# A change to a kernel

A Trainium2 kernel in Tile. Each change is traced through the code before it is run; then its result is given, and at the end why.

## The inputs

From the reference program:

~~~python
D_MODEL = 1024
BATCH = 1
SEQ = 1024
DEPTH = 1
DEC_BATCH = 8
DEC_SEQ = 8
PAST_LEN = 8192
PAGE_SIZE = 128
N_META = 16
D_CONV = D_MODEL
D_POOL = D_MODEL
CONV_WIDTH = 31
POOL_WINDOWS = (2, 4, 8, 16)
N_POOL_GROUPS = len(POOL_WINDOWS)
POOL_GROUP = D_POOL // N_POOL_GROUPS
POOL_MAX = max(POOL_WINDOWS)
CONV_BUF = CONV_WIDTH - 1
POOL_BUF = POOL_MAX - 1
RMS_EPS = 1e-6
LN_EPS = 1e-5
SPLITS = (D_CONV, D_CONV, D_CONV, D_POOL, D_POOL, D_MODEL, D_MODEL)
D_IN = sum(SPLITS)
kernel_name = "gated_conformer_conv_multiscale_pool_decoder_step"
_drawn_inputs = setup_inputs
def setup_inputs(seed: int = 0) -> dict:
    key = jax.random.key(seed)
    ks = jax.random.split(key, 20)
    f32 = jnp.float32
    nrm = lambda k, s, sc: jax.random.normal(k, s, f32) * sc
    return {
        'x_prompt': nrm(ks[0], (BATCH, SEQ, D_MODEL), 1.0),
        'x_sample': nrm(ks[1], (DEC_BATCH, DEC_SEQ, D_MODEL), 1.0),
        'state_conv': nrm(ks[2], (DEPTH, DEC_BATCH, CONV_BUF, D_CONV), 0.5),
        'state_pool': nrm(ks[3], (DEPTH, DEC_BATCH, POOL_BUF, D_POOL), 1.0),
        'meta_tokens': nrm(ks[4], (N_META, D_MODEL), 1.0),
        'norm_g': 1.0 + nrm(ks[5], (DEPTH, D_MODEL), 0.1),
        'w_in': nrm(ks[6], (DEPTH, D_MODEL, D_IN), D_MODEL ** -0.5),
        'conv_w': nrm(ks[7], (DEPTH, CONV_WIDTH, D_CONV), CONV_WIDTH ** -0.5),
        'conv_b': nrm(ks[8], (DEPTH, D_CONV), 0.01),
        'ln_g': 1.0 + nrm(ks[9], (DEPTH, D_CONV), 0.1),
        'ln_b': nrm(ks[10], (DEPTH, D_CONV), 0.01),
        'w_conv_out': nrm(ks[11], (DEPTH, D_CONV, D_MODEL), D_CONV ** -0.5),
        'w_pool_mix': nrm(ks[12], (DEPTH, N_POOL_GROUPS, POOL_GROUP, POOL_GROUP), POOL_GROUP ** -0.5),
        'pool_scale': 1.0 + nrm(ks[13], (DEPTH, D_POOL), 0.1),
        'w_pool_out': nrm(ks[14], (DEPTH, D_POOL, D_MODEL), D_POOL ** -0.5),
        'w_out': nrm(ks[15], (DEPTH, D_MODEL, D_MODEL), D_MODEL ** -0.5),
        'final_g': 1.0 + nrm(ks[16], (D_MODEL,), 0.1),
    }
def setup_inputs(seed=0):
    import zlib
    import numpy as np
    out = dict(_drawn_inputs(seed))
    spreads = {}
    factors = {'conv_b': 8.0, 'ln_b': 30.904}
    for name, (base, spread) in spreads.items():
        noise = np.random.default_rng([zlib.crc32(name.encode()), seed]).standard_normal(out[name].shape)
        drawn = base * np.exp(spread * noise) if base else spread * noise
        out[name] = __import__('jax').numpy.asarray(drawn.astype(out[name].dtype))
    for name, factor in factors.items():
        out[name] = (out[name] * factor).astype(out[name].dtype)
    return out
~~~

## The kernel

This version passes the check below. Parts that the changes do not touch are left out, as marked.

~~~python
from collections import deque
from contextlib import ExitStack
import concourse.bass as bass
import concourse.tile as tile
from concourse import mybir
from concourse._compat import with_exitstack
F32 = mybir.dt.float32
F32R = mybir.dt.float32r
AF = mybir.ActivationFunctionType
ALU = mybir.AluOpType
AX = mybir.AxisListType
P = 128
D = 1024
NK = D // P
NQ = NK // 2
META = 16
SEQ = 1024
TP = META + SEQ
DB, DS = 8, 8
TS = DB * DS
TALL = TP + TS
N1 = TALL // 3
T2 = TALL - META
CW = 31
CB = CW - 1
PB = 15
HM, HP, HS = META // 2, SEQ // 2, TS // 2
HT = HM + HP + HS
H2 = HP + HS
UNITS1 = ((0, HT // 2), (HT // 2, HT))
UNITS2 = ((HM, HM + H2 // 2), (HM + H2 // 2, HT))
UNITS3 = ((0, H2 // 2), (H2 // 2, H2))
ES = CB + DS
PS = PB + DS
# ... lines 35 to 44 stand in the diff
ON_DVE = ("q4",)
def t_op(n):
    return 0.22 + n / 960
VG, GG, SG, PG, PSG, GAG, GBG = (8 * i for i in range(7))
OFF_NG, OFF_CB, OFF_LG, OFF_LB, OFF_PS, OFF_CW = 0, 8, 16, 24, 32, 40
NPAR = 40 + NK * CW
@with_exitstack
def hybrid_trunk_kernel(
    ctx: ExitStack,
    tc: tile.TileContext,
    xT: bass.AP,
    xres: bass.AP,
    sconv: bass.AP,
    spool: bass.AP,
# ... lines 59 to 61 left out
    w_in: bass.AP,
    w_co: bass.AP,
    w_mix: bass.AP,
# ... lines 65 to 70 left out
    o_cs: bass.AP,
    o_ps: bass.AP,
):
    nc = tc.nc
    act, dve, pe, pool, sp = nc.scalar, nc.vector, nc.tensor, nc.gpsimd, nc.sync
    const = ctx.enter_context(tc.tile_pool(name="const", bufs=1))
    wp = ctx.enter_context(tc.tile_pool(name="wp", bufs=1))
    sl = ctx.enter_context(tc.tile_pool(name="sl", bufs=NSLOT))
    sm = ctx.enter_context(tc.tile_pool(name="sm", bufs=2))
    dram = ctx.enter_context(tc.tile_pool(name="dram", bufs=1, space=bass.MemoryType.DRAM))
    ps2 = ctx.enter_context(tc.tile_pool(name="ps2", bufs=4, space=bass.MemoryType.PSUM))
    def slot(name, shape=(T2,), dt=F32):
        return sl.tile([P, *shape], dt, tag="slot", name=name, bufs=NSLOT)
    def bank2(name):
# ... lines 85 to 91 stand in the diff
    def col(off, i):
        return pv[:, off + i : off + i + 1]
    def split(dst_h, dst_l, src):
        act.copy(dst_h, src)
        dve.tensor_tensor(dst_l, src, dst_h.bitcast(F32), ALU.subtract)
    def split_dma(dst_h, dst_l, src):
        act.copy(dst_h, src)
        act.mul(dst_l, dst_h.bitcast(F32), -1.0)
        pool.dma_start(out=dst_l, in_=src, accum_op=ALU.add)
    def half_raw(name):
        return wp.tile([P, NQ, P], F32, tag="ws", name=name, bufs=NWS)
    def op_tile(name, shape):
        return wp.tile([P, *shape], F32R, tag="wop", name=name, bufs=NOP)
    def half(name, n=HT, dt=F32):
        return wp.tile([P, n], dt, tag="z", name=name, bufs=NZ, padded_shape=[P, HT])
    def half2(name, n):
        return half(name, n).rearrange("p (a b) -> p a b", a=2)
    def v3(ap, n):
        return ap.rearrange("p (a b) -> p a b", b=n)
    def gemm(out, w, xs, units, ks, first, last):
        for k in ks:
            for i, (a, b) in enumerate(((0, 0), (0, 1), (1, 0))):
                for u, (lo, hi) in enumerate(units):
                    pe.matmul(
                        out[:, u, : hi - lo],
                        w(k, a),
                        xs(k, b)[:, lo:hi],
                        start=first and k == ks[0] and i == 0,
                        stop=last and k == ks[-1] and i == 2,
                        skip_group_check=True,
                    )
    due = []
    clock = {"pe": 0.0, "dve": 0.0, "step": 0}
    def defer(steps, run):
        due.append((clock["step"] + steps, run))
    def step(us):
        clock["step"] += 1
        clock["pe"] += us
        for x in [x for x in due if x[0] <= clock["step"]]:
            due.remove(x)
            x[1]()
    def refine(r, a, t):
        dve.tensor_tensor(t, r, r, ALU.mult)
# ... lines 135 to 142 stand in the diff
            for u in range(2):
                c = slice(u * n // 2, (u + 1) * n // 2)
                for i in range(2):
                    pe.matmul(ps[:, u, : n // 2], ones, hl[i][:, half, c], start=(i == 0), stop=(i == 1))
            act.copy(v3(out[:, half], n // 2), ps[:, :, : n // 2])
        return out
    def inv_root(a, n, eps, name):
        r, t = slot(f"ir_{name}", (2, n)), slot(f"it_{name}", (2, n))
        dve.tensor_scalar(t, a, eps, None, ALU.add)
        act.activation(r, t, AF.Ln)
        act.activation(r, r, AF.Exp, scale=-0.5)
        act.activation(t, r, AF.Square)
        dve.scalar_tensor_tensor(t, a, eps, t, ALU.add, ALU.mult)
        dve.tensor_scalar(t, t, -0.5, 1.5, ALU.mult, ALU.add)
        dve.tensor_tensor(r, r, t, ALU.mult)
        return r
    xs = [slot(f"x{k}", (2, HT)) for k in range(NK)]
    xg = [[slot(f"xg{h}{k}", (2, HT), F32R) for k in range(NK)] for h in range(2)]
    def scale_x(k, h, c):
        src = xs[k][:, h, c]
        hi, lo = xg[h][k][:, 0, c], xg[h][k][:, 1, c]
        act.mul(hi, src, col(OFF_NG, k))
        dve.scalar_tensor_tensor(lo, src, col(OFF_NG, k), hi.bitcast(F32), ALU.mult, ALU.subtract)
    warm = bank2("warm")
    for _ in range(WARM):
        pe.matmul(warm[:, 0, :P], ones32, ones32, start=True, stop=True)
    NF = 4
    d_raw = dram.tile([NK, P, 2, HT], F32, name="d_raw")
    w_raw = [[half_raw(f"raw_p{i}{b}") for b in range(2)] for i in range(NX)]
    ws = []
    for i in range(NX):
        ws.append([op_tile(f"w{s}_p{i}", (NK, P)) if i < 3 else slot(f"w{s}_p{i}", (NK, P), F32R) for s in "hl"])
# ... lines 175 to 180 left out
        sp.dma_start(out=raw_part(i, lo, hi), in_=w_in[PG + i][:, lo:hi])
# ... lines 182 to 184 left out
        sp.dma_start(out=xs[k][:, h, c], in_=xT[k, :, h * HT + c.start : h * HT + c.stop])
    for lo, hi in cuts:
# ... lines 187 to 196 left out
        for lo in (0, NQ):
# ... lines 198 to 200 left out
    def keep_raw(j, h, ps):
        z = half(f"rawp{j}{h}")
        act.copy(v3(z, HT // 2), ps[:, :, : HT // 2])
        act.dma_start(out=d_raw[j][:, h], in_=z)
# ... lines 205 to 215 left out
    outs = [bank2(f"pp{i}0") for i in range(NF)]
    for lo, hi in cuts:
# ... lines 218 to 228 left out
    for i in range(NF, NX):
        for lo in (0, NQ):
            split_first(i, lo, lo + NQ)
    for k in range(NK):
        scale_x(k, 1, full)
    def squares(ks):
        for k in ks:
            if k == 0:
                act.activation(xsum, xs[0], AF.Square)
            else:
                sq = slot(f"xsq{k}", (2, HT))
                act.activation(sq, xs[k], AF.Square)
                dve.tensor_tensor(xsum, xsum, sq, ALU.add)
    squares((0, 1))
    for i in range(NF):
        keep_raw(i, 0, outs[i])
    for i in range(NF, NX):
        ps = bank2(f"pp{i}0")
        plain(ps, ws[i], 0, every)
        outs.append(ps)
    squares((2, 3, 4, 5, 6, 7))
    for i in range(NF, NX):
        keep_raw(i, 0, outs[i])
    def plain1(i):
        outs[i] = bank2(f"pp{i}1")
        plain(outs[i], ws[i], 1, every)
    plain1(0)
    xtot = totals(xsum, HT, "x")
    rms = inv_root(xtot, HT, RMS_EPS, "x")
    keep_raw(0, 1, outs[0])
    hx = [[], []]
    def split_x(h, ks, how):
        for k in ks:
# ... lines 262 to 283 stand in the diff
    def push(group, soon=False):
        todo.insert(1 if soon and todo else len(todo), deque(group))
    def fill(until=None):
        while todo and (until is None or clock["dve"] < until):
            if not todo[0]:
                todo.popleft()
                continue
            cost, run = todo[0].popleft()
            clock["dve"] += cost
            run()
    class Block:
        def __init__(self, src, name):
            self.name, self.src = name, src
        def load(self):
            self.raw = [half_raw(f"raw{b}_{self.name}") for b in range(2)]
            for b in range(2):
                sp.dma_start(out=self.raw[b], in_=self.src[:, b * NQ : (b + 1) * NQ])
        def split(self, how=split_dma):
            self.op = []
            for b in range(2):
                o = op_tile(f"w{b}_{self.name}", (2, NQ, P))
                how(o[:, 0], o[:, 1], self.raw[b])
                self.op.append(o)
        def __call__(self, k, s):
            return self.op[k // NQ][:, s, k % NQ]
    class Weights:
        def __init__(self, src, name):
            self.name = name
            a, b, c, d = (x[:, i * NQ : (i + 1) * NQ] for x in src for i in range(2))
            self.src = {"a": ("a", a), "q3": ("c", c), "q2": ("d", d), "b": ("b", b)}
            self.raw, self.op = {}, {}
        def load(self, what):
            if what in self.src:
                key, src = self.src[what]
                self.raw[key] = half_raw(f"{key}_{self.name}")
                sp.dma_start(out=self.raw[key], in_=src)
        def sum(self, what):
# ... lines 321 to 325 left out
        def split(self, what):
            o = op_tile(f"wo{what}_{self.name}", (2, NQ, P))
            if what in ON_DVE:
                split(o[:, 0], o[:, 1], self.raw[what])
                spend(512)
            else:
                split_dma(o[:, 0], o[:, 1], self.raw[what])
            self.op[what] = o
    queue = []
    def prepare(t):
        for lead, f in (
            (LEAD_LOAD, Weights.load),
            (LEAD_SUM, Weights.sum),
            (LEAD_SPLIT, Weights.split),
# ... lines 340 to 343 left out
    def product(out, w, t, units, first, last):
        prepare(clock["t"])
        gemm(out, lambda k, s: w[:, s, k], lambda k, s: t[k][:, s], units, tuple(range(NQ)), first, last)
        clock["t"] += 1
        step(T_PRODUCT)
    def seven(w, units, put):
        n = units[0][1] - units[0][0]
        name = w.name
        def product_of(out, what, t, first, last):
            product(out, w.op.pop(what), t_ops[t], units, first, last)
        def keep(what):
            z = half2(f"{what}_{name}", 2 * n)
            act.copy(z, x[:, :, :n])
            return z
# ... lines 358 to 369 stand in the diff
        fill(clock["pe"])
        product_of(y, "b", "21", False, True)
        put(0, 0, y[:, :, :n])
        fill(clock["pe"])
        product_of(x, "q1", "T1", False, False)
        c4 = keep("c4")
        fill(clock["pe"])
        yield
        fill(clock["pe"] - t_op(2 * n))
        dve.scalar_tensor_tensor(c4, v[:, :, :n], -1.0, c4, ALU.mult, ALU.subtract)
        spend(2 * n)
        product_of(x, "q4", "22", False, True)
        put(0, 1, x[:, :, :n])
        yield
        fill(clock["pe"])
        product_of(v, "d", "T4", False, True)
        put(1, 1, c4)
        yield
        dve.scalar_tensor_tensor(c2, v[:, :, :n], -1.0, c2, ALU.mult, ALU.subtract)
# ... lines 389 to 398 stand in the diff
    def parts4(z):
        return z[:, :HM], z[:, HM : HM + HP], v3(z[:, HM + HP :], DS)
    lraw = {}
    def pool_load(j):
        if j < NK:
# ... lines 404 to 409 stand in the diff
        def start():
# ... lines 411 to 417 stand in the diff
                    e[:, META + h * HP : META + (h + 1) * HP],
                    es[:, h * DB // 2 : (h + 1) * DB // 2, PB:],
                )
                for o, r, f in zip(dst, parts4(lraw[j][h]), parts4(rms[:, h])):
                    if j < NX:
# ... lines 423 to 430 stand in the diff
            cur[2] = slot(f"pw{j}_{d}", (TP,))
            cur[3] = st.tile([P, DB, PS], F32, tag="pws", name=f"pws{j}_{d}")
            dve.tensor_tensor(cur[2][:, lo:], s[:, lo:], s[:, lo - d : TP - d], ALU.add)
# ... lines 434 to 475 stand in the diff
            Conv.more()
        @staticmethod
        def more():
            for x in chunks:
                if len(Conv.fetched) < 2 and not hasattr(x, "e"):
                    Conv.fetched.append(x)
                    x.fetch()
# ... lines 483 to 495 stand in the diff
            s = v3(self.e[:, META + k : TP + k], HP)
            if k == 0:
                self.c = slot(f"c{i}", (2, H2))
            c = self.c[:, :, :HP]
            if k == 0:
                dve.tensor_scalar(c, s, wk, col(OFF_CB, i), ALU.mult, ALU.add)
            else:
                dve.scalar_tensor_tensor(c, s, wk, c, ALU.mult, ALU.add)
        def sample(self, b):
            i = self.i
            wk = pv[:, OFF_CW + i * CW : OFF_CW + (i + 1) * CW].unsqueeze(1).to_broadcast([P, DS, CW])
            tap = half(f"tap{i}{b}", 2 * DS * CW).rearrange("p (b t k) -> p b t k", b=2, t=DS)
            for b2 in range(2):
                src = self.es[:, b + b2, : DS + CW - 1]
                win = bass.AP(src.tensor, src.offset, [src.ap[0], [1, DS], [1, CW]])
                dve.tensor_tensor(tap[:, b2], win, wk, ALU.mult)
            cs = self.c[:, :, HP:]
            o = cs[:, b // 4, b % 4 * DS : (b % 4 + 2) * DS]
            dve.tensor_reduce(o, tap.rearrange("p b t k -> p (b t) k"), AX.X, ALU.add)
            if b == DB - 2:
                dve.tensor_scalar(cs, cs, col(OFF_CB, i), None, ALU.add)
# ... lines 517 to 531 stand in the diff
            z = half(f"zp{i}{h}")
            act.copy(v3(z, HT // 2), ps)
            act.dma_start(out=d_raw[i][:, h], in_=z)
        elif kind == "g":
# ... lines 536 to 556 stand in the diff
        s3, s1, s2, s4 = (half(f"ts{i}{k}") for i in (3, 1, 2, 4))
        dve.tensor_tensor(s3, xb[:, 1], xa[:, 1], ALU.subtract)
        dve.tensor_tensor(s1, xa[:, 0], xa[:, 1], ALU.subtract)
        dve.scalar_tensor_tensor(s2, s1, -1.0, xb[:, 1], ALU.mult, ALU.subtract)
        dve.scalar_tensor_tensor(s4, s2, -1.0, xb[:, 0], ALU.mult, ALU.subtract)
        spend(HT, 4)
        for name, src in (("T3", s3), ("T2", s2), ("T1", s1), ("T4", s4)):
            t = slot(f"t{name}{k}", (2, HT), F32R)
# ... lines 565 to 571 stand in the diff
    }
    pairs = []
    for name in ORDER.split():
        for r1, r2, name, units, put in steps[name[0]](int(name[1])):
            w = Weights((r1, r2), name)
            pairs.append((w, seven(w, units, put)))
    queue.append((pairs[0][0], "a"))
    for n, (w, _) in enumerate(pairs):
        queue += [(w, x) for x in ("q3", "q2", "b", "q1")]
        if n + 1 < len(pairs):
            queue.append((pairs[n + 1][0], "a"))
        queue += [(w, x) for x in ("q4", "d")]
    def of_half(t):
        return v3(t, H2 // 2)
    def fetch_half(src, h, name):
        t = half(f"{name}{h}", H2)
        sp.dma_start(out=t, in_=src[:, h])
        return t
    def gemm_half(name, w, xs, h, nk):
        ps = bank2(f"{name}{h}")
        gemm(ps, w, lambda k, s: xs[k][h][:, s], UNITS3, tuple(range(nk)), True, True)
        return ps[:, :, : H2 // 2]
    def operand(name, src, how):
# ... lines 595 to 615 stand in the diff
    for n, (kind, i) in enumerate(blocks):
        left = len(blocks) - n
# ... lines 618 to 624 stand in the diff
            for t in range(-LEAD_LOAD, -LEAD_SPLIT):
                prepare(t)
        for h in (0, 1) if left > 1 else (1, 0):
            ps = bank2(f"p{kind}{i}{h}")
# ... lines 629 to 636 stand in the diff
                if h:
                    make_t(2, split)
                    make_t(3, split)
            if left > 1:
                fill(clock["pe"])
        if kind == "p":
            push(pool_work(i), soon=False)
# ... lines 644 to 744 stand in the diff
    def load_merge(d):
        ltb[d] = [fetch_half(d_tb[d], h, f"ltb{d}") for h in range(2)]
        lga[d] = [fetch_half(d_sga[d], h, f"lga{d}") for h in range(2)]
    def load_wo(k, tiles):
        wo[k] = []
        for n in range(2):
            raw = half_raw(f"rawo{k}{n}").rearrange("p a b -> p (a b)")
            sp.dma_start(out=raw, in_=w_out[k][:, n * 512 : (n + 1) * 512])
            t = tiles(n)
            split(t[0], t[1], raw)
            wo[k].append(t)
    def wo_op(k):
        def tiles(n):
            o = op_tile(f"wo{k}{n}", (2, 512))
            return o[:, 0], o[:, 1]
        return tiles
    def wo_slot(k):
        def tiles(n):
            o = slot(f"wo{k}{n}", (2, 512), F32R)
            return o[:, 0], o[:, 1]
        return tiles
    def wo_ws(k):
        def tiles(n):
            return [
                wp.tile([P, 512], F32R, tag="ws", name=f"wo{k}{n}{s}", bufs=NWS) for s in "hl"
            ]
        return tiles
    load_merge(0)
    for d in range(NK):
        if d + 1 < NK:
            load_merge(d + 1)
# ... lines 776 to 782 stand in the diff
            load_wo(1, wo_op(1))
        mx.append([])
        for h in range(2):
            ps = gemm_half(f"pco{d}", co[d], cx, h, NK)
            ga = lga[d][h]
            dve.tensor_tensor(of_half(ga), ps, of_half(ga), ALU.mult)
            dve.tensor_tensor(ga, ga, ltb[d][h], ALU.add)
            mx[d].append(operand(f"mx{d}{h}", ga, split))
            step(6.0)
            if d == 7 and h == 0:
                for k in range(2, 6):
                    load_wo(k, wo_slot(k))
    for k in range(6, NK):
        load_wo(k, wo_slot(k))
    fgb = slot("fgb", (D,))
    sp.dma_start(out=fgb, in_=fg.to_broadcast([P, D]))
    def finish(xr, halves_, dst, name):
# ... lines 800 to 802 left out
        sq = slot(f"sq{name}", (D,))
        for ns, add in halves_:
            add()
            c = slice(ns[0] * 512, ns[-1] * 512 + 512)
            act.activation(sq[:rows, c], xr[:, c], AF.Square, accum_out=a1 if ns[0] else a0)
            if ns[0] == 0:
                dve.tensor_scalar(a, a0, 1.0 / D, RMS_EPS, ALU.mult, ALU.add)
            else:
                dve.scalar_tensor_tensor(a, a1, 1.0 / D, a, ALU.mult, ALU.add)
            dve.tensor_tensor(xr[:, c], xr[:, c], fgb[:rows, c], ALU.mult)
# ... lines 813 to 830 left out
    def prompt_tile(i, parts_):
        lo = i % 4 * P
        xr = slot(f"xr{i}", (D,))
        sp.dma_start(out=xr, in_=xres[i * P : i * P + P])
        h, l = (lambda k, s=s: mx[k][i // 4][:, s, lo : lo + P] for s in range(2))
        def part(ns):
            def add():
                ps = bank2(f"pwo{i}_{ns[0]}")
                project(ps, ((h, 0), (h, 1), (l, 0)), ns)
                c = slice(ns[0] * 512, ns[-1] * 512 + 512)
                dve.tensor_tensor(v3(xr[:, c], 512), ps[:, : len(ns)], v3(xr[:, c], 512), ALU.add)
            return ns, add
# ... lines 843 to 849 left out
    def sample_tile():
        xr = slot("xrs", (D,))
        sp.dma_start(out=xr[:TS], in_=xres[SEQ:])
        low = slot("low", (D,))
        hl = lambda k: both[:, k * P : (k + 1) * P]
        def add():
            ps = bank2("pwos")
# ... lines 857 to 867 left out
def kernel(**inputs):
# ... lines 869 to 914 left out
    for name in _INS:
        a = data[name]
        arrays[f"in_{name}"] = a
        args.append(nc.dram_tensor(f"in_{name}", a.shape, mybir.dt.from_np(a.dtype), kind="ExternalInput").ap())
    for i, shape in enumerate(_OUTS):
        args.append(nc.dram_tensor(f"out_{i}", shape, F32, kind="ExternalOutput").ap())
# ... lines 921 to 932 left out
~~~

## The check

Each version is built for the chip and then run in the instruction-level simulator with its race detector on. The run must end, and the outputs must be finite and agree with the reference within bounds. A version can fail by a data race, a semaphore race, a deadlock, NaN or inf, wrong values, a read of memory that it has not written, or a refusal by the build. The simulator fills memory that was never written with NaN and refuses most reads of bytes that still belong to an earlier tile. Tile gives a tile its slot at its first write; tiles of one tag take their slots in the order in which the code first writes them, while other ready work may be reordered; a deadlock over slots is found when the kernel is built.

## Change 1, to the kernel above

~~~diff
--- before.py
+++ after.py
@@ -35,10 +35,10 @@
 WINDOWS = (2, 4, 8, 16)
 RMS_EPS = 1e-6
 LN_EPS = 1e-5
-NSLOT, NWS, NOP, NZ = 35, 10, 6, 8
+NSLOT, NWS, NOP, NZ = 34, 10, 6, 11
 WARM = 8
 NX = 6
-BLOCKS = "p6 p7 " + " ".join(f"g{i} v{i}" for i in range(8))
+BLOCKS = "g0 v0 p6 p7 " + " ".join(f"g{i} v{i}" for i in range(1, 8))
 ORDER = "q0 q1 q2 q3 b0 b1 b2 b3 a0 a1 a2 a3 s0 s1 s2 s3"
 LEAD_LOAD, LEAD_SUM, LEAD_SPLIT = 8, 5, 4
 T_PRODUCT = 3.0
@@ -85,7 +85,7 @@
         return ps2.tile([P, 2, 512], F32, tag="bank2", name=name, bufs=4)
     ctx.enter_context(tc.manual_schedule(engines={e.engine for e in (act, dve, pe, pool, sp)}))
     pv = const.tile([P, NPAR], F32, name="pv")
-    ones32 = const.tile([P, P], F32, name="ones32")
+    ones32 = slot("ones32", (P,))
     ones = const.tile([P, P], F32R, name="ones")
     pool.memset(ones32, 1.0 / D)
     pool.tensor_copy(ones, ones32)
@@ -135,8 +135,12 @@
         dve.scalar_tensor_tensor(t, t, -0.5, a, ALU.mult, ALU.mult)
         dve.scalar_tensor_tensor(r, t, 1.5, r, ALU.add, ALU.mult)
     def totals(s, n, name):
+        return total_products(total_parts(s, n, name), n, name)
+    def total_parts(s, n, name):
         hl = [slot(f"sum{x}_{name}", (2, n), F32R) for x in "hl"]
         split(hl[0], hl[1], s)
+        return hl
+    def total_products(hl, n, name):
         out = slot(f"total_{name}", (2, n))
         for half in range(2):
             ps = bank2(f"pt{half}_{name}")
@@ -262,22 +266,26 @@
             t = slot(f"hx{h}{k}", (2, HT), F32R)
             how(t[:, 0], t[:, 1], xs[k][:, h])
             hx[h].append(t)
-    for k in range(NK):
-        dve.scalar_tensor_tensor(xs[k], xs[k], col(OFF_NG, k), rms, ALU.mult, ALU.mult)
-        split_x(0, (k,), split)
+    def norm_x(ks):
+        for k in ks:
+            dve.scalar_tensor_tensor(xs[k], xs[k], col(OFF_NG, k), rms, ALU.mult, ALU.mult)
+            split_x(0, (k,), split)
     plain1(1)
+    keep_raw(1, 1, outs[1])
     plain1(2)
-    keep_raw(1, 1, outs[1])
+    norm_x((0,))
+    keep_raw(2, 1, outs[2])
+    norm_x((1, 2, 3))
+    plain1(3)
+    keep_raw(3, 1, outs[3])
+    norm_x((4, 5, 6))
+    plain1(4)
+    keep_raw(4, 1, outs[4])
+    norm_x((7,))
     split_x(1, (0, 1), split)
-    plain1(3)
-    keep_raw(2, 1, outs[2])
-    split_x(1, (2, 3), split)
-    plain1(4)
-    keep_raw(3, 1, outs[3])
-    split_x(1, (4, 5), split)
     plain1(5)
-    keep_raw(4, 1, outs[4])
-    split_x(1, (6, 7), split)
+    keep_raw(5, 1, outs[5])
+    split_x(1, (2, 3, 4, 5, 6, 7), split)
     todo = deque()
     def spend(n, count=1):
         clock["dve"] += count * t_op(n)
@@ -358,12 +366,11 @@
         x = bank2(f"px_{name}")
         product_of(x, "a", "11", True, False)
         yield
-        y = bank2(f"py_{name}")
-        act.copy(y[:, :, :n], x[:, :, :n])
-        yield
         v = bank2(f"pv_{name}")
         product_of(v, "q3", "T3", True, False)
         yield
+        y = bank2(f"py_{name}")
+        act.copy(y[:, :, :n], x[:, :, :n])
         fill(clock["pe"])
         product_of(x, "q2", "T2", False, False)
         c2 = keep("c2")
@@ -389,10 +396,9 @@
         spend(2 * n)
         put(1, 0, c2)
         fill(clock["pe"])
-    d_gate, d_sga, d_sgb, d_sa, d_c, d_tb = (
-        dram.tile([NK, P, 2, H2], F32, name=f"d_{x}") for x in ("gate", "sga", "sgb", "sa", "c", "tb")
+    d_pool, d_q, d_sga, d_sgb, d_sa, d_c, d_tb = (
+        dram.tile([NK, P, 2, H2], F32, name=f"d_{x}") for x in ("pool", "q", "sga", "sgb", "sa", "c", "tb")
     )
-    d_pool = dram.tile([NK, P, 2, 2, H2], F32, name="d_pool")
     st = ctx.enter_context(tc.tile_pool(name="st", bufs=2))
     def parts(z):
         return z[:, :HM], z[:, HM : HM + HP], z[:, HM + HP :]
@@ -404,6 +410,8 @@
             lraw[j] = [half(f"lraw{j}{h}") for h in range(2)]
             for h in range(2):
                 sp.dma_start(out=lraw[j][h], in_=d_raw[j][:, h])
+            lraw[j].append(st.tile([P, DB, PB], F32, tag="pst", name=f"pst{j}", bufs=3))
+            sp.dma_start(out=lraw[j][2], in_=spool[j])
     def pool_work(j):
         w = WINDOWS[j // 2]
         cur = []
@@ -411,7 +419,7 @@
             e = slot(f"pe{j}", (TP,))
             es = st.tile([P, DB, PS], F32, tag="pes", name=f"pes{j}", bufs=2)
             cur.extend((e, es, e, es))
-            sp.dma_start(out=es[:, :, :PB], in_=spool[j])
+            stage = lraw[j][2]
             for h in range(2):
                 dst = (
                     e[:, h * HM : (h + 1) * HM],
@@ -423,8 +431,10 @@
                         dve.tensor_tensor(o, r, f, ALU.mult)
                     else:
                         dve.tensor_copy(o, r)
+            pool.tensor_copy(es[:, :, :PB], stage)
+            pool.tensor_copy(stage, es[:, :, DS:])
             defer(2, lambda: sp.dma_start(out=o_pp[j], in_=e[:, TP - PB : TP]))
-            defer(2, lambda: sp.dma_start(out=o_ps[j], in_=es[:, :, DS:]))
+            defer(1, lambda: sp.dma_start(out=o_ps[j], in_=stage))
         def window(d):
             lo = 2 * d - 1
             s, ss = cur[2:]
@@ -434,42 +444,57 @@
             dve.tensor_tensor(cur[3][:, :, lo:], ss[:, :, lo:], ss[:, :, lo - d : PS - d], ALU.add)
         def last():
             e, es, s, ss = cur
-            dve.scalar_tensor_tensor(s[:, META:], s[:, META:], 1.0 / w, e[:, META:], ALU.mult, ALU.subtract)
-            dve.scalar_tensor_tensor(ss[:, :, PB:], ss[:, :, PB:], 1.0 / w, es[:, :, PB:], ALU.mult, ALU.subtract)
-        def out(h):
-            s, ss = cur[2:]
-            o = slot(f"poolop{j}{h}", (2, H2), F32R)
-            b = slice(h * DB // 2, (h + 1) * DB // 2)
-            split_dma(o[:, 0, :HP], o[:, 1, :HP], s[:, META + h * HP : META + (h + 1) * HP])
-            split(v3(o[:, 0, HP:], DS), v3(o[:, 1, HP:], DS), ss[:, b, PB:])
-            defer(3, lambda: sp.dma_start(out=d_pool[j][:, h], in_=o.bitcast(F32)))
+            o = slot(f"pool{j}", (2, H2))
+            dve.scalar_tensor_tensor(
+                o[:, :, :HP], v3(s[:, META:], HP), 1.0 / w, v3(e[:, META:], HP), ALU.mult, ALU.subtract
+            )
+            for h in range(2):
+                c = slice(h * DB // 2, (h + 1) * DB // 2)
+                dve.scalar_tensor_tensor(
+                    v3(o[:, h, HP:], DS), ss[:, c, PB:], 1.0 / w, es[:, c, PB:], ALU.mult, ALU.subtract
+                )
+            defer(1, lambda: sp.dma_start(out=d_pool[j], in_=o))
         work = [(0.0, lambda: pool_load(j + 1)), (2 * (t_op(HP) + 0.5), start)]
         d = 1
         while d < w:
             work.append((t_op(TP) + t_op(DB * PS), lambda d=d: window(d)))
             d *= 2
         work.append((t_op(SEQ) + t_op(TS), last))
-        for h in range(2):
-            work.append((0.25, lambda h=h: out(h)))
         return work
     def flat(z):
         return z.rearrange("p a b -> p (a b)")
-    def gate_pair(i, base, name, func, dst):
+    def gate_pair(i, base, name, func, dst, keep=None, n=H2):
         def put(b, h, z):
             o = z
             if not b:
-                o = half2(f"z{name}{i}{b}{h}", H2)
+                o = half2(f"z{name}{i}{b}{h}", n)
             act.activation(o, z, func)
-            act.dma_start(out=dst[2 * i + b][:, h], in_=flat(o))
-        return [(w_in[base + 2 * i], w_in[base + 2 * i + 1], f"{name}{i}", UNITS2, put)]
+            if keep is None:
+                act.dma_start(out=dst[2 * i + b][:, h], in_=flat(o))
+            else:
+                keep[2 * i + b, h] = flat(o)
+        return [(w_in[base + 2 * i], w_in[base + 2 * i + 1], f"{name}{i}", UNITS2 if n == H2 else UNITS1, put)]
+    glu_gate, pool_gate = {}, {}
+    def value_pair(i):
+        def put(b, h, z):
+            glu(2 * i + b, h, glu_gate.pop((2 * i + b, h)), z)
+            if (b, h) in ((0, 1), (1, 0)):
+                Conv(2 * i + b)
+        return [(w_in[VG + 2 * i], w_in[VG + 2 * i + 1], f"v{i}", UNITS1, put)]
     csum = []
-    d_e = dram.tile([NK, P, TP], F32, name="d_e")
+    d_e = dram.tile([NK, P, CB + TP], F32, name="d_e")
     d_es = dram.tile([NK, P, DB, DS], F32, name="d_es")
+    zeros = const.tile([P, CB], F32, name="zeros")
+    pool.memset(zeros, 0.0)
+    for i in range(NK):
+        sp.dma_start(out=d_e[i][:, :CB], in_=zeros)
     class Conv:
-        fetched = []
+        fetched, keep = [], False
         def __init__(self, i):
             self.i = i
             work = [(t_op(SEQ) if k else 0.75, lambda k=k: self.taps(k)) for k in range(CW)]
+            work.insert(20, (0.0, self.join))
+            work.insert(0, (0.0, self.sample_load))
             work += [(1.5, lambda b=b: self.sample(b)) for b in range(0, DB, 2)]
             push(work + [(0.0, self.store)])
             chunks.append(self)
@@ -483,13 +508,21 @@
         def fetch(self):
             i = self.i
             e = self.e = slot(f"ce{i}", (CB + TP,))
-            es = self.es = st.tile([P, DB, ES], F32, tag="ces", name=f"ces{i}", bufs=2)
-            pool.memset(e[:, :CB], 0.0)
-            sp.dma_start(out=e[:, CB:], in_=d_e[i])
-            sp.dma_start(out=es[:, :, :CB], in_=sconv[i])
-            sp.dma_start(out=es[:, :, CB:], in_=d_es[i])
+            sp.dma_start(out=e, in_=d_e[i])
             defer(3, lambda: sp.dma_start(out=o_cp[i], in_=e[:, TP : TP + CB]))
-            defer(3, lambda: sp.dma_start(out=o_cs[i], in_=es[:, :, DS:]))
+        def sample_load(self):
+            i = self.i
+            self.state = st.tile([P, DB, CB], F32, tag="cst", name=f"cst{i}", bufs=1)
+            self.new = st.tile([P, DB, DS], F32, tag="csn", name=f"csn{i}", bufs=1)
+            sp.dma_start(out=self.state, in_=sconv[i])
+            sp.dma_start(out=self.new, in_=d_es[i])
+        def join(self):
+            i, state = self.i, self.state
+            es = self.es = st.tile([P, DB, ES], F32, tag="ces", name=f"ces{i}", bufs=1)
+            pool.tensor_copy(es[:, :, :CB], state)
+            pool.tensor_copy(es[:, :, CB:], self.new)
+            pool.tensor_copy(state, es[:, :, DS:])
+            defer(1, lambda: sp.dma_start(out=o_cs[i], in_=state))
         def taps(self, k):
             i = self.i
             wk = col(OFF_CW, i * CW + k)
@@ -517,15 +550,28 @@
         def store(self):
             Conv.fetched.remove(self)
             Conv.more()
-            defer(2, self.put)
+            self.stored = not Conv.keep
+            if self.stored:
+                defer(2, self.put)
         def put(self):
-            sp.dma_start(out=d_c[self.i], in_=self.c)
+            c = self.__dict__.pop("c")
+            sp.dma_start(out=d_c[self.i], in_=c)
             if not csum:
                 csum.append(dram.tile([P, 2, H2], F32, name="d_csum"))
-                sp.dma_start(out=csum[0], in_=self.c)
+                sp.dma_start(out=csum[0], in_=c)
             else:
-                pool.dma_start(out=csum[0], in_=self.c, accum_op=ALU.add)
+                pool.dma_start(out=csum[0], in_=c, accum_op=ALU.add)
     chunks = []
+    def glu(i, h, z, ps):
+        dve.tensor_tensor(v3(z, HT // 2), ps, v3(z, HT // 2), ALU.mult)
+        spend(HT)
+        m, p, s = parts4(z)
+        def out():
+            lo = CB + META + h * HP
+            sp.dma_start(out=d_e[i][:, lo : lo + HP], in_=p)
+            sp.dma_start(out=d_e[i][:, CB + h * HM : CB + (h + 1) * HM], in_=m)
+            sp.dma_start(out=d_es[i][:, h * DB // 2 : (h + 1) * DB // 2], in_=s)
+        defer(1, out)
     sg = {}
     def put_block(kind, i, h, ps):
         if kind == "p":
@@ -536,21 +582,13 @@
             sg[h] = half(f"zg{i}{h}")
             act.activation(v3(sg[h], HT // 2), ps, AF.Sigmoid)
         else:
-            z = sg.pop(h)
-            dve.tensor_tensor(v3(z, HT // 2), ps, v3(z, HT // 2), ALU.mult)
-            spend(HT)
-            m, p, s = parts4(z)
-            def out():
-                sp.dma_start(out=d_e[i][:, META + h * HP : META + (h + 1) * HP], in_=p)
-                sp.dma_start(out=d_e[i][:, h * HM : (h + 1) * HM], in_=m)
-                sp.dma_start(out=d_es[i][:, h * DB // 2 : (h + 1) * DB // 2], in_=s)
-            defer(1, out)
+            glu(i, h, sg.pop(h), ps)
     base = {"p": PG, "g": GG, "v": VG}
     blocks = [(b[0], int(b[1])) for b in BLOCKS.split()]
     ops = [Block(w_in[base[kind] + i], f"{kind}{i}") for kind, i in blocks]
     ops[0].load()
     ops[1].load()
-    ops[0].split()
+    ops[0].split(split)
     t_ops = {"11": hx[0][:NQ], "21": hx[0][NQ:], "22": hx[1][NQ:]}
     def make_t(k, how):
         xa, xb = xs[k], xs[NQ + k]
@@ -565,7 +603,9 @@
             t_ops.setdefault(name, []).append(t)
             how(t[:, 0], t[:, 1], src)
     steps = {
-        "q": lambda i: gate_pair(i, PSG, "q", AF.Silu, d_gate),
+        "g": lambda i: gate_pair(i, GG, "g", AF.Sigmoid, None, glu_gate, HT),
+        "v": value_pair,
+        "q": lambda i: gate_pair(i, PSG, "q", AF.Silu, None, pool_gate),
         "b": lambda i: gate_pair(i, GBG, "b", AF.Sigmoid, d_sgb),
         "a": lambda i: gate_pair(i, GAG, "a", AF.Sigmoid, d_sga),
         "s": lambda i: gate_pair(i, SG, "s", AF.Silu, d_sa),
@@ -595,21 +635,44 @@
         o = slot(name, (2, H2), F32R)
         how(o[:, 0], o[:, 1], src)
         return o
-    pooled, wm = {}, {}
-    def load_pooled(j):
-        pooled[j] = [slot(f"lp{j}{h}", (2, H2), F32R) for h in range(2)]
-        for h in range(2):
-            sp.dma_start(out=pooled[j][h].bitcast(F32), in_=d_pool[j][:, h])
-    def load_mix(g):
-        raw = half_raw(f"mraw{g}")
-        sp.dma_start(out=raw.rearrange("p k c -> p (k c)"), in_=w_mix[g].rearrange("p k c -> p (k c)"))
-        wm[g] = op_tile(f"m{g}", (2, 2, 2 * P))
-        split(wm[g][:, 0], wm[g][:, 1], raw.rearrange("p (k a) c -> p k (a c)", k=2))
+    class Mix:
+        def __init__(self, g):
+            self.g = g
+            self.raw, self.x = {}, {}
+        def load(self, h):
+            for k in range(2):
+                self.raw[k, h] = fetch_half(d_pool[2 * self.g + k], h, f"lp{2 * self.g + k}")
+        def load_w(self):
+            g = self.g
+            self.wraw = half_raw(f"mraw{g}")
+            sp.dma_start(out=self.wraw.rearrange("p k c -> p (k c)"), in_=w_mix[g].rearrange("p k c -> p (k c)"))
+        def split_w(self):
+            self.w = op_tile(f"m{self.g}", (2, 2, 2 * P))
+            split(self.w[:, 0], self.w[:, 1], self.wraw.rearrange("p (k a) c -> p k (a c)", k=2))
+            spend(512)
+            del self.wraw
+        def split(self, h):
+            for k in range(2):
+                self.x[k, h] = operand(f"px{2 * self.g + k}{h}", self.raw.pop((k, h)), split)
+                spend(H2)
+        def part(self, h, i):
+            j = 2 * self.g + i
+            ps = gemm_half(
+                f"pmix{j}",
+                lambda k, s: self.w[:, s, k, i * P : (i + 1) * P],
+                [{h: self.x[k, h]} for k in range(2)],
+                h,
+                2,
+            )
+            step(1.5)
+            return j, h, ps
+        def gate(self, j, h, ps):
+            z = pool_gate.pop((j, h))
+            dve.scalar_tensor_tensor(of_half(z), ps, col(OFF_PS, j), of_half(z), ALU.mult, ALU.mult)
+            spend(H2)
+            defer(1, lambda: sp.dma_start(out=d_q[j][:, h], in_=z))
     po = [Block(w_po[d], f"po{d}") for d in range(NK)]
     co = [Block(w_co[d], f"co{d}") for d in range(NK)]
-    lgate = {}
-    def load_gate(j):
-        lgate[j] = [fetch_half(d_gate[j], h, f"lg{j}") for h in range(2)]
     pool_load(0)
     for j in range(NX):
         push(pool_work(j))
@@ -618,7 +681,8 @@
         if n + 2 < len(blocks):
             ops[n + 2].load()
         if n + 1 < len(blocks):
-            ops[n + 1].split()
+            ops[n + 1].split(split)
+            spend(512, 2)
         if left in (3, 2):
             make_t(3 - left, split_dma)
         if left == 1:
@@ -629,8 +693,6 @@
             gemm(ps, ops[n], lambda k, s: hx[h][k][:, s], UNITS1, every, True, True)
             put_block(kind, i, h, ps[:, :, : HT // 2])
             step(2 * T_PRODUCT)
-            if n == 0 and h == 0:
-                keep_raw(5, 1, outs[5])
             if left == 1:
                 for t in (-4, -3) if h else (-2, -1):
                     prepare(t)
@@ -644,101 +706,126 @@
         if kind == "v":
             Conv(i)
     clock["t"] = 0
+    names = ORDER.split()
+    first_q = names.index("q0")
+    q, qraw = [], {}
+    def load_q(j):
+        qraw[j] = [fetch_half(d_q[j], h, f"lq{j}") for h in range(2)]
+    def split_q(j):
+        q.append([operand(f"q{j}{h}", z, split) for h, z in enumerate(qraw.pop(j))])
+        spend(H2, 2)
     cur = pairs[0][1]
-    next(cur), next(cur), next(cur)
+    next(cur), next(cur)
     after = iter(())
+    mix = None
     for n in range(len(pairs)):
-        nxt = pairs[n + 1][1] if n + 1 < len(pairs) else None
+        nxt = pairs[n + 1][1] if n + 1 < len(pairs) else iter(())
+        if mix:
+            mix.split(0)
+            mix.split_w()
+            mix.load(1)
+        if n + 1 == len(pairs):
+            for j, t in enumerate((1, 1, 2, 2, 3, 4, 5, 5)):
+                if j > 1:
+                    defer(t - 2, lambda j=j: load_q(j)) if t > 2 else load_q(j)
+                defer(t, lambda j=j: split_q(j))
+            defer(1, po[0].load)
+            defer(3, po[1].load)
+            defer(5, lambda: po[0].split(split))
         next(after, None)
         next(cur)
-        if nxt:
-            next(nxt)
+        if mix:
+            mix.gate(*mix.part(0, 0))
+        next(nxt, None)
+        if mix:
+            mix.gate(*mix.part(0, 1))
+            mix.split(1)
+        next(cur)
+        if mix:
+            mix.gate(*mix.part(1, 0))
+        if 0 <= n - first_q < 4:
+            coming = Mix(n - first_q)
+            coming.load(0)
+            coming.load_w()
         else:
-            load_mix(0)
-            load_gate(0)
-            load_pooled(0)
-            load_pooled(1)
+            coming = None
+        if n + 2 == len(pairs):
+            load_q(0)
+            load_q(1)
         next(cur)
-        if nxt:
-            next(nxt)
-        next(cur)
-        if nxt:
-            next(nxt)
+        tail = mix.part(1, 1) if mix else None
+        next(nxt, None)
+        if tail:
+            mix.gate(*tail)
+        mix = coming
         after, cur = cur, nxt
     next(after, None)
-    fill()
-    load_pooled(2)
-    load_gate(1)
-    q = []
-    for j in range(NK):
-        if j + 3 < NK:
-            load_pooled(j + 3)
-        if j + 2 < NK:
-            load_gate(j + 2)
-        if j % 2 == 0 and j < 6:
-            load_mix(j // 2 + 1)
-        if j == 4:
-            po[0].load()
-            po[0].split()
-        if j == 6:
-            po[1].load()
-        g, i = j // 2, j % 2
-        q.append([])
-        for h in range(2):
-            ps = gemm_half(
-                f"pmix{j}", lambda k, s: wm[g][:, s, k, i * P : (i + 1) * P], [pooled[2 * g], pooled[2 * g + 1]], h, 2
-            )
-            z = lgate[j][h]
-            dve.scalar_tensor_tensor(of_half(z), ps, col(OFF_PS, j), of_half(z), ALU.mult, ALU.mult)
-            q[j].append(operand(f"q{j}{h}", z, split))
-            step(1.5)
-    conv = [slot(f"lc{i}", (2, H2)) for i in range(NK)]
-    lcsum = slot("lcsum", (2, H2))
-    sp.dma_start(out=lcsum, in_=csum[0])
-    cx = []
-    lsa = {}
+    Conv.keep = True
+    conv, cx, lsa, norm = {}, [], {}, {}
     def load_sa(i):
-        lsa[i] = [fetch_half(d_sa[i], h, f"lsa{i}") for h in range(2)]
-    def branch_a(i, how):
+        if i < NK:
+            lsa[i] = [fetch_half(d_sa[i], h, f"lsa{i}") for h in range(2)]
+    def load_conv(lo, hi):
+        for i in range(lo, hi):
+            if getattr(chunks[i], "stored", False):
+                conv[i] = slot(f"lc{i}", (2, H2))
+                sp.dma_start(out=conv[i], in_=d_c[i])
+    def load_sum():
+        norm["sum"] = slot("lcsum", (2, H2))
+        sp.dma_start(out=norm["sum"], in_=csum[0])
+    def sum_rest(i):
+        if not chunks[i].stored:
+            conv[i] = chunks[i].c
+            dve.tensor_tensor(norm["sum"], norm["sum"], conv[i], ALU.add)
+    def begin_totals(key, name, work):
+        parts_ = total_parts(norm[key], H2, name)
+        def run():
+            norm[name] = total_products(parts_, H2, name)
+            push(work)
+        defer(1, run)
+    def centre(i):
+        if i < NK:
+            dve.tensor_tensor(conv[i], conv[i], norm["mean"], ALU.subtract)
+            norm[i] = slot("vsum" if i == 0 else f"csq{i}", (2, H2))
+            act.activation(norm[i], conv[i], AF.Square)
+        if i > 1:
+            dve.tensor_tensor(norm[0], norm[0], norm.pop(i - 1), ALU.add)
+    def root():
+        norm["rstd"] = inv_root(norm["var"], H2, LN_EPS, "c")
+        load_sa(0)
+        load_sa(1)
+    def branch_a(i):
+        load_sa(i + 2)
         cx.append([])
-        dve.tensor_tensor(conv[i], conv[i], rstd, ALU.mult)
+        dve.tensor_tensor(conv[i], conv[i], norm["rstd"], ALU.mult)
         act.activation(conv[i], conv[i], AF.Silu, bias=col(OFF_LB, i), scale=col(OFF_LG, i))
         for h in range(2):
             dve.tensor_tensor(conv[i][:, h], conv[i][:, h], lsa[i][h], ALU.mult)
-            cx[i].append(operand(f"cx{i}{h}", conv[i][:, h], how))
+            cx[i].append(operand(f"cx{i}{h}", conv[i][:, h], split))
+    finish_a = [(5.0, root)] + [(5.2, lambda i=i: branch_a(i)) for i in range(NK)]
+    squares_ = [(2.7, lambda i=i: centre(i)) for i in range(NK + 1)]
+    squares_.append((1.3, lambda: begin_totals(0, "var", finish_a)))
+    push([(1.3, lambda i=i: sum_rest(i)) for i in range(NK)] + [(1.3, lambda: begin_totals("sum", "mean", squares_))])
     for d in range(NK):
         (po + co)[d + 2].load()
         lb = [fetch_half(d_sgb[d], h, f"lb{d}") for h in range(2)]
-        if d == 0:
-            for i in range(NK):
-                sp.dma_start(out=conv[i], in_=d_c[i])
-        (po + co)[d + 1].split()
-        if d == 1:
-            mean = totals(lcsum, H2, "m")
-        if d == 5:
-            rstd = inv_root(totals(vsum, H2, "v"), H2, LN_EPS, "c")
-        if d >= 5:
-            for i in ((0, 1), (2, 3, 4), (5, 6, 7))[d - 5]:
-                load_sa(i)
+        (po + co)[d + 1].split(split)
+        spend(512, 2)
         for h in range(2):
             ps = gemm_half(f"ppo{d}", po[d], q, h, NK)
             dve.tensor_tensor(of_half(lb[h]), ps, of_half(lb[h]), ALU.mult)
+            spend(H2)
             defer(1, lambda d=d, h=h, z=lb[h]: sp.dma_start(out=d_tb[d][:, h], in_=z))
-            step(6.0)
-            if h == 1:
-                continue
-            for i in {1: (0, 1), 2: (2, 3, 4), 3: (5, 6, 7)}.get(d, ()):
-                dve.tensor_tensor(conv[i], conv[i], mean, ALU.subtract)
-                if i == 0:
-                    vsum = slot("vsum", (2, H2))
-                    act.activation(vsum, conv[i], AF.Square)
-                else:
-                    sq = slot(f"csq{i}", (2, H2))
-                    act.activation(sq, conv[i], AF.Square)
-                    dve.tensor_tensor(vsum, vsum, sq, ALU.add)
-            if d >= 5:
-                for i in ((0, 1), (2, 3, 4), (5, 6, 7))[d - 5]:
-                    branch_a(i, split if i % 2 else split_dma)
+            step(2 * T_PRODUCT)
+            if d == 0:
+                load_conv(h * 4, h * 4 + 4)
+                if h:
+                    load_sum()
+            else:
+                fill(clock["pe"])
+    while todo or due:
+        fill()
+        step(0.0)
     mx = []
     wo = {}
     ltb, lga = {}, {}
@@ -776,7 +863,7 @@
         if d + 2 < NK:
             co[d + 2].load()
         if d + 1 < NK:
-            co[d + 1].split(split_dma if d < 4 else split)
+            co[d + 1].split(split)
         if d == 6:
             load_wo(0, wo_ws(0))
         if d == 7:
~~~

### Trace

1. Diff, in order.
 - Constants: `NSLOT` 35→34, `NZ` 8→11; `BLOCKS` runs g0 v0 before p6 p7.
 - `ones32` moves to tag "slot".
 - `totals` becomes `total_parts` plus `total_products`.
 - Prologue: `norm_x`, `split_x` and `keep_raw` are reordered; `keep_raw(5, 1)` moves ahead of the blocks.
 - `seven`: bank tile y is taken after v, and one yield goes.
 - DRAM: `d_gate` goes, `d_q` comes, `d_pool` becomes [NK, P, 2, H2], and `d_e` gains CB zero columns.
 - Pool work: stage tile "pst" (3 bufs), Pool copies, one slot `pool{j}`.
 - `gate_pair` can keep its halves in SBUF.
 - Conv: tags cst, csn, ces with one buffer each; `join`; `stored`.
 - `Mix` runs inside the pair loop; q splits are deferred into the last pair.
 - The LayerNorm chain becomes `todo` work; all block splits use `split`.

2. SBUF bytes per partition. HT = 8+512+32 = 552. A slot is 2·552·4 = 4416 B.
 - Before: 35·4416 = 154560; ws 20480; wop 24576; z 8·2208 = 17664; pv 1152; ones and ones32 1024; pes 1472; pws 1472; ces 2432. Sum 224832.
 - After: 150144; 20480; 24576; z 24288; 1152; ones 512; zeros 128; pes 1472; pws 1472; pst 3·480 = 1440; cst 960; csn 256; ces 1216. Sum 228096.
 - The Trainium skill gives 224 KiB active (229376) and about 208 KiB after the descriptor scratch. The passing version already exceeds 208 KiB, so the scratch is not fully taken from this build. At most 1280 B remain for `sm`, whose tiles stand in left-out lines; the printed `a`, `a0`, `a1` look like small columns. It fits if `sm` is small; this stays a risk.

3. Slots in the prologue. xs 8, xg 16, ws 6 (i = 3..5), xsum 1, one square: 32. `ones32` was last read by the printed warm matmuls. After `inv_root`: xs 8, xg[1] 8, ws 6, rms 1 = 23; eight hx[0] tiles give at most 31, and `plain1(3)`, `plain1(4)` free four. Six more hx[1] follow `plain1(5)`, which frees the rest. Under 34.

4. Is `d_raw[6]` loaded before p6 writes it? `pool_load(6)` is the first item of `pool_work(5)`. Costs of pools 0 to 4: 5.80·2 + 7.51·2 + 9.23 = 35.8. Spends by block n=2: 3·1.51 + 2·0.80 = 6.1, so the DVE clock needs about 42 before that item. p6 is n=2: its h=1 `put_block` is traced before the step to 36 and before `fill(36)`. The load therefore falls in n=3, after both halves are written. `pool_load(7)` sits in `pool_work(6)`, behind Conv(0)'s 45 units. Closed by the counts.

5. Pool work. `pool.tensor_copy(stage, es[:, :, DS:])` reads columns 8 to 22; 8 to 14 come from the Pool copy just before and 15 to 22 from the DVE loop. `stage` leaves with `defer(1)`. Tiles j, j+1 and one pending make 3, the buffer count. Both Pool operands are in SBUF and each core reads its own partitions.

6. Conv order. `glu` defers `out` by 1 and the following `step` runs it before `Conv(i)` fetches, so `d_e` and `d_es` are written; columns :CB come from `zeros`. After both inserts the list is sample_load, taps 0 to 19, join, taps 20 to 30, samples. The first sample follows join, so `self.es` exists.
 Does cst with one buffer deadlock? The `o_cs` DMA comes one step after join, and the next `sample_load` is 11·1.29 + 6 = 20 units later. The longest gaps between fills are the last block plus two products (18, less about 6 of `make_t`) and d=0 plus one step (18, less about 5). Both stay under 20, so a step intervenes. The unbounded `fill()` at the end would break this only if whole convolutions remained. Work until then: convolutions 363, pools 57, spends about 180, total 600, against a PE clock of 660 after d=7. None remain.

7. Slots with the T operands. t_ops holds 12 hx and 16 T = 28. Add two ce, c, one c awaiting `put`: 32. `Mix.split(0)` adds 2; `part(0,0)` and `part(0,1)` are both issued before `split(1)`, so only 2 px tiles live: 34 of 34. Tight, but it closes. In the last pair T3 and the "11" operands are already spent, so 8 slots are free before the first q tiles.

8. PSUM, four tiles. Entering `next(cur)`: x, v; y makes 3 and is released after `put(0, 0`. A mix tile: 3. `next(nxt)` takes x': x, v, x', then `part(0,1)`: 4. After q4 x is free. `tail`, v, x' and v' make 4; `next(after)` releases v before the next y. No cycle.
 y is seeded by ACT and then accumulated with start False. The Trainium skill's PSUM page says ACT writes do not change `has_written`, so the bank's previous matmuls must have left columns 0 to 271 set. Former tenants write 276 columns (UNITS1) or 272 (UNITS2, UNITS3) in both banks on 128 partitions; the bits are set.

9. Tag z, 11. Within the pair loop: four kept gates, two lp halves, c2, z00, c4 and one tap = 10. The (1,0) gate is put by `next(after, None)` before `part(0, 1)` needs it. Last pair: q0 to q3 hold 8, c2 of pair 14 makes 9; step 1 splits q0 and q1 before `load_q(4)`. `po` loop: at most six lsa, two lb, one pending lb = 9.

10. Tag wop, 6: with LEAD_SPLIT 4, products t to t+4 hold 5 and `Mix.w` makes 6. `po[0].split` runs at step 5, after the last weight was multiplied. Tag ws gains one `mraw`; the sums that decide its peak are left out. With loads 8 ahead and splits 4 ahead, the visible raws number about 5 to 7 of 10.

11. Data in DRAM. `d_pool` g is read by `Mix.load` at pair g; pools end near DVE work 150, within the blocks' 216. `d_q` is written by pair 4 and read from pair 14. A chunk finishing late in the pairs has `stored` true and its put within 2 steps; `load_conv(4, 8)` and `load_sum` follow the second step of d=0. Later chunks have `stored` False, and `sum_rest` takes `.c` and adds it. No convolution is missed or counted twice.

12. LayerNorm chain. `centre(i)` squares i and adds i-1; `centre(8)` adds the seventh. `begin_totals` pushes the next group from a deferred run, and `while todo or due` drains it. Slots at `branch_a(7)`: q 16, conv[7] 1, cx 16 = 33, rstd being read last before the operands. In the merge loop's d=7, cx 8, mx 15 and wo 8 give 31. Correct with 34.

13. Weighing. No fault is established. The riskiest new access is the early load of `d_raw[6]`, closed by `put_block(kind, i, h, ps[:, :, : HT // 2])` standing before the step to 36. The remaining risks are bytes for `sm`, ws raws in left-out lines, and slot counts that reach their limit exactly. The forecast is a pass.

Verdict before the run: it passes the check (chance of passing: 73 in 100).

### Result

The version passed the check. It also gave the right result on a Trainium2 chip.

## Why change 1 passed

A near version deadlocked:

~~~text
DeadlockException: Deadlock detected!
Tile pst2_1149 (needed by I-1150, InstDMACopy from kernel.py::414) is waiting for a slot of tag 'pst' of pool 'st' (bufs=2); all of that tag's slots are held by pst0_1006, pst1_1073.
If the tiles on a line above must be live at the same time, raise bufs= for their tag or give some of them another tag.
  line 1008, in kernel: with tile.TileContext(nc) as tc:
~~~

From that version to this one:

~~~diff
--- before.py
+++ after.py
@@ -86,5 +86,5 @@
     ctx.enter_context(tc.manual_schedule(engines={e.engine for e in (act, dve, pe, pool, sp)}))
     pv = const.tile([P, NPAR], F32, name="pv")
-    ones32 = const.tile([P, P], F32, name="ones32")
+    ones32 = slot("ones32", (P,))
     ones = const.tile([P, P], F32R, name="ones")
     pool.memset(ones32, 1.0 / D)
@@ -411,5 +411,5 @@
             for h in range(2):
                 sp.dma_start(out=lraw[j][h], in_=d_raw[j][:, h])
-            lraw[j].append(st.tile([P, DB, PB], F32, tag="pst", name=f"pst{j}", bufs=2))
+            lraw[j].append(st.tile([P, DB, PB], F32, tag="pst", name=f"pst{j}", bufs=3))
             sp.dma_start(out=lraw[j][2], in_=spool[j])
     def pool_work(j):
@@ -435,5 +435,5 @@
             pool.tensor_copy(stage, es[:, :, DS:])
             defer(2, lambda: sp.dma_start(out=o_pp[j], in_=e[:, TP - PB : TP]))
-            defer(2, lambda: sp.dma_start(out=o_ps[j], in_=stage))
+            defer(1, lambda: sp.dma_start(out=o_ps[j], in_=stage))
         def window(d):
             lo = 2 * d - 1
~~~

The easiest place to break was the new "pst" staging tile. In program order on SP, pst2's load is issued by `pool_load(2)`, the first item of pool 1's work. The store that frees pst0 is deferred from `start` of pool 0.

By the printed costs, pool 0's `start` runs in the fill after step 1. Its work costs 5.80 and takes the DVE clock from 1.51 to 7.30, so `pool_load(2)` falls in the fill after step 2. In the near version, `defer(2, lambda: sp.dma_start(out=o_ps[j], in_=stage))` becomes due only at step 3. SP would then have to issue pst2's load, I-1150, ahead of the store that frees pst0. With `bufs=2` both slots are held, which is the message's report: pst0_1006 and pst1_1073.

This version stores with `defer(1, ...)`. `step` runs the due list before the fill, so pst0's store is issued at step 2, ahead of the load. `bufs=3` also gives pst2 a slot of its own. Either edit alone appears to clear this pair, but neither was run alone. The rule comes from the message and the code: where `manual_schedule` fixes the order of that queue, as here, the freeing store must precede, on that queue, the load that needs its slot.

The trace in hindsight. The forecast was right. Step 5 decided the tag that broke nearby: "Tiles j, j+1 and one pending make 3, the buffer count". It did not place the store before the next load on SP, and step 13 ranked another access riskiest.

Step 6 is false twice. "pools 57": two each of 5.80, 7.51, 9.23 and 10.94 give 67. "a PE clock of 660 after d=7": 216 + 336 + 24 + 96 = 672. With the spends kept at 180, work is about 610, still below it.

The byte total of 228096 recounts. Steps 2 and 10 rested on left-out lines, and the 180 of spends is an estimate. The build settles the doubts about `sm`, ws and the exact slot counts.

To carry over. When a change adds a staging tile whose freeing store is deferred by steps, place that store and the load that reuses its slot in the program order of their queue, using the fill costs. Count the tag's buffers at that point.
